# A change to a kernel

A Trainium2 kernel in raw Bass. Each change is traced through the code before it is run; then its result is given, and at the end why.

## The inputs

From the reference program:

~~~python
D_MODEL = 1024
BATCH = 1
SEQ = 1024
DEPTH = 2
GRID_W = 64
CTX_LEN = 256
CHUNK = 64
LN_EPS = 1e-5
GLA_WIDTH = D_MODEL // 2
GLA_HEADS = 4
GLA_DV = GLA_WIDTH // GLA_HEADS
GLA_DK = GLA_DV // 2
GLA_GATE_RANK = 16
GLA_GATE_NORM = 16.0
GLA_SIZES = (GLA_HEADS * GLA_DK, GLA_HEADS * GLA_DK, GLA_WIDTH, GLA_WIDTH, GLA_GATE_RANK, GLA_GATE_RANK)
GLA_COLS = sum(GLA_SIZES)
RWKV_WIDTH = D_MODEL // 2
RWKV_HEAD_DIM = 64
RWKV_HEADS = RWKV_WIDTH // RWKV_HEAD_DIM
RWKV_DECAY_RANK = 64
RWKV_ICLR_RANK = 64
RWKV_DECAY_SCALE = 0.6065306597
RWKV_GN_EPS = 64e-5
RWKV_SIZES = (RWKV_WIDTH, RWKV_WIDTH, RWKV_WIDTH, RWKV_WIDTH, RWKV_DECAY_RANK, RWKV_DECAY_RANK, RWKV_ICLR_RANK, RWKV_ICLR_RANK)
RWKV_COLS = sum(RWKV_SIZES)
EVEN_IN = GLA_COLS + RWKV_COLS
EVEN_OUT = GLA_WIDTH + RWKV_WIDTH
MLSTM_INNER = 2 * D_MODEL
MLSTM_HEADS = 4
MLSTM_DH = MLSTM_INNER // MLSTM_HEADS
QKV_BLOCK = 4
CONV_K = 3
kernel_name = 'hybrid_gla_rwkv7_mlstm_prefix_flow_block'
~~~

The reference program's inputs, by name, type and shape:

~~~text
x: float32 [1, 1024, 1024]
c: float32 [1, 1024]
ctx: float32 [1, 256, 1024]
c_ctx: float32 [1024]
mod_w: float32 [2, 1024, 3072]
mod_b: float32 [2, 3072]
ln_g: float32 [2, 1024]
ln_b: float32 [2, 1024]
e_w_in: float32 [1, 1024, 3872]
e_w_out: float32 [1, 1024, 1024]
gla_wa2_f: float32 [1, 16, 256]
gla_ba_f: float32 [1, 256]
gla_wa2_b: float32 [1, 16, 256]
gla_ba_b: float32 [1, 256]
gla_norm_g: float32 [1, 128]
rwkv_mu: float32 [1, 2304]
rwkv_w0_f: float32 [1, 512]
rwkv_ww2_f: float32 [1, 64, 512]
rwkv_w0_b: float32 [1, 512]
rwkv_ww2_b: float32 [1, 64, 512]
rwkv_a0_f: float32 [1, 512]
rwkv_wa2_f: float32 [1, 64, 512]
rwkv_a0_b: float32 [1, 512]
rwkv_wa2_b: float32 [1, 64, 512]
rwkv_k_k: float32 [1, 512]
rwkv_k_a: float32 [1, 512]
rwkv_r_k: float32 [1, 512]
rwkv_gn_g: float32 [1, 512]
rwkv_gn_b: float32 [1, 512]
o_w_in: float32 [1, 1024, 4096]
o_w_out: float32 [1, 2048, 1024]
ml_conv_w: float32 [1, 3, 3, 1, 2048]
ml_conv_b: float32 [1, 2048]
ml_wq: float32 [1, 512, 4, 4]
ml_wk: float32 [1, 512, 4, 4]
ml_wv: float32 [1, 512, 4, 4]
ml_wi_f: float32 [1, 6144, 4]
ml_bi_f: float32 [1, 4]
ml_wf_f: float32 [1, 6144, 4]
ml_bf_f: float32 [1, 4]
ml_wi_b: float32 [1, 6144, 4]
ml_bi_b: float32 [1, 4]
ml_wf_b: float32 [1, 6144, 4]
ml_bf_b: float32 [1, 4]
ml_norm_g: float32 [1, 2048]
ml_skip: float32 [1, 2048]
~~~

## The kernel

This version passes the check below. Parts that the changes do not touch are left out, as marked.

~~~python
from contextlib import ExitStack, contextmanager
import numpy as np
import concourse.bass as bass
from concourse import mybir
F32 = mybir.dt.float32
F32R = mybir.dt.float32r
I32 = mybir.dt.int32
ALU = mybir.AluOpType
ACT = mybir.ActivationFunctionType
P = 128
D = 1024
CTX = 256
SEQ = 1024
T = CTX + SEQ
KT = D // P
# ... lines 16 to 66 left out
def phase(nc, names):
    with ExitStack() as ctx:
        handles = [ctx.enter_context(nc.semaphore(n)) for n in names.split()]
        with nc.Block() as block:
            yield block, dict(zip(names.split(), handles))
# ... lines 72 to 74 left out
class Steps:
    def __init__(self, eng, sem):
        self.eng, self.sem, self.n = eng, sem, 0
# ... lines 78 to 81 left out
    def wait(self):
        self.eng.wait_ge(self.sem, self.n)
    def publish(self, ins, sem, value):
        ins.then_inc(sem, 1)
        self.eng.wait_ge(sem, value)
    def link(self, ins):
        self.add(ins)
        self.wait()
# ... lines 90 to 124 left out
def load_mod_bias(eng, A, modb, layer, sem):
    for g in range(GROUPS4):
        v = A.p["mod_b"][layer:layer + 1, g * GCOLS:(g + 1) * GCOLS]
        for i in range(2):
            eng.dma_start(modb[32 * g + i:32 * g + i + 1, :], v).then_inc(sem, 16)
def setup_phase(nc, A, G, xnat):
    with ExitStack() as ctx:
        def sb(n, s):
            return ctx.enter_context(nc.sbuf_tensor(n, s, F32))
# ... lines 134 to 141 left out
        sems = "consts x_in c_in c_ps rows_in zeroed modb_in w0 w1 w2 w3 w4 w5 w6 w7 cols cols_sb cond_sb mod_ps mod_row vec_ps vec_sb gate_ps gate_sb stored"
        with phase(nc, sems) as (block, s):
            w_in = [s[f"w{k}"] for k in range(KT)]
            tiles = [modw[:, k] for k in range(KT)]
            @block.sync
            def _(sp):
                sp.dma_start(G.cst[:], A.consts[:, 0:G.ends[0]]).then_inc(s["consts"], 16)
                for k in range(KT):
                    sp.dma_start(tiles[k], A.mod_w[0, k * P:(k + 1) * P, :]).then_inc(w_in[k], 16)
# ... lines 151 to 189 left out
            def _(pe):
# ... lines 191 to 194 left out
                for k in range(KT):
                    pe.wait_ge(w_in[k], 16)
                    last = mod_matmuls(pe, PS, 0, G.cond, tiles[k], k)
# ... lines 198 to 233 left out
def modulate_split(nc, G, layer, xnat, hi, lo, full, first_loads, n_first, first_high, first_low):
    PS = G.PS
    jobs = [(k, at, w) for k in range(KT) for at, w in ((0, CTX), (CTX, 512), (CTX + 512, 512))]
    with phase(nc, "w_in small_in turned taken hi_ok lo_dve lo_pool w_hi w_lo") as (block, s):
        def low_part(eng, n):
            k, at, w = jobs[n]
            eng.wait_ge(s["hi_ok"], n + 1)
            eng.tensor_tensor(lo[:, k, at:at + w], full[:, n % 4, 0:w], hi[:, k, at:at + w].bitcast(F32),
                              ALU.subtract).then_inc(s["lo_pool" if n % 2 else "lo_dve"], 1)
# ... lines 243 to 247 left out
        def _(pe):
            for n, (k, at, w) in enumerate(jobs):
                if n >= 4:
                    pe.wait_ge(s["taken"], n - 3)
# ... lines 252 to 255 left out
        def _(dve):
            for n, (k, at, w) in enumerate(jobs):
# ... lines 258 to 261 left out
                dve.tensor_scalar(full[:, n % 4, 0:w], PS[:, n % 4, 0:w], G.modc[:, layer, 8 + k, which:which + 1],
                                  G.modc[:, layer, k, which:which + 1], ALU.mult, ALU.add).then_inc(s["taken"], 1)
# ... lines 264 to 266 left out
        def _(act):
            for n, (k, at, w) in enumerate(jobs):
                act.wait_ge(s["taken"], n + 1)
# ... lines 270 to 300 left out
def shift_mix(dve, step, raw, out, keep, mus, done=None, value=0):
# ... lines 302 to 327 left out
def count(tiles, n):
    return tiles.index(n) + 1
def values_phase(nc, A, G, hi, lo, free, win, w, wh, wl, wvh, wvl, wlr):
# ... lines 331 to 335 left out
    sems = ("w_in0 w_in1 hi_ok lo_pool lr_ps lg_ok m_in0 m_in1 mod_k zeroed modb_in mod_row vec_ps vec_sb gate_ps gate_sb "
            "v_ps v_sb v_out0 v_out1 small step")
    with phase(nc, sems) as (block, s):
        w_in, m_in, v_out = [s["w_in0"], s["w_in1"]], [s["m_in0"], s["m_in1"]], [s["v_out0"], s["v_out1"]]
# ... lines 340 to 427 left out
        def _(pool):
            for q in (1, 2, 3):
                pool.wait_ge(s["hi_ok"], q)
                pool.tensor_tensor(wvl[:, :, part(q)], w[:, q % 2], wvh[:, :, part(q)].bitcast(F32), ALU.subtract).then_inc(s["lo_pool"], 1)
            pool.wait_ge(s["hi_ok"], 4)
            pool.tensor_tensor(wl[0][:], w[:, 0], wh[0][:].bitcast(F32), ALU.subtract).then_inc(s["lo_pool"], 1)
        @block.vector
        def _(dve):
            step = Steps(dve, s["step"])
# ... lines 437 to 446 left out
def project_phase(nc, A, G, xnat, hi, lo, LW, LA):
    win = A.p["e_w_in"][0].rearrange("(k p) n -> p k n", p=P)
    with ExitStack() as ctx:
        def sb(n, s, t=F32):
            return ctx.enter_context(nc.sbuf_tensor(n, s, t))
        free = xnat[:].rearrange("p c d -> p (c d)")
        w = sb("w_in0", [P, 2, KT, P])
# ... lines 454 to 456 left out
        with nc.sbuf_tensor("w_v_hi", [P, KT, 4 * P], F32R) as wvh, nc.sbuf_tensor("w_v_lo", [P, KT, 4 * P], F32R) as wvl, \
                nc.sbuf_tensor("w_lr", [P, KT, 32], F32) as wlr:
# ... lines 459 to 464 left out
            def first_low(pool):
                return pool.tensor_tensor(wvl[:, :, 0:P], w[:, 0], wvh[:, :, 0:P].bitcast(F32), ALU.subtract)
# ... lines 467 to 496 left out
        sems = ("w_in0 w_in1 hi_ok lo_ok prod evicted mixed posted stored0 stored1 step consts lr_in k_in r_in v_in "
                "pp_ps by_act by_dve sq_ok c_ok ln_ok root e_ok pl_ok ready0 ready1 rk_ok kh_ok st0 st1 st_pl st_bonus pstep half_ok")
        with phase(nc, sems) as (block, s):
            w_in, stored = [s["w_in0"], s["w_in1"]], [s["stored0"], s["stored1"]]
            ready, st = [s["ready0"], s["ready1"]], [s["st0"], s["st1"]]
            def made(eng, n):
                if n in POSTED0:
                    eng.wait_ge(s["posted"], count(POSTED0, n))
                elif n in MIXED0:
                    eng.wait_ge(s["mixed"], count(MIXED0, n))
                else:
                    eng.wait_ge(s["evicted"], n + 1)
            def slot_free(eng, n):
                m = STORED0.index(n)
                if m >= OUTS0:
                    eng.wait_ge(stored[m % OUTS0], 16 * (m // OUTS0))
            def in_memory(eng, n):
                m = STORED0.index(n)
                eng.wait_ge(stored[m % OUTS0], 16 * (m // OUTS0 + 1))
# ... lines 516 to 617 left out
            def _(act):
# ... lines 619 to 649 left out
                def prep(n):
# ... lines 651 to 655 left out
                    if k == 2:
# ... lines 657 to 659 left out
                        act.activation(khs, khs, ACT.Exp, scale=-0.5).then_inc(s["root"], 1)
# ... lines 661 to 682 left out
            def _(pool):
                for n in range(1, last + 1):
                    pool.wait_ge(s["hi_ok"], n)
                    pool.tensor_tensor(wl[n % 2][:], w[:, n % 2], wh[n % 2][:].bitcast(F32), ALU.subtract).then_inc(s["lo_ok"], 1)
            @block.vector
            def _(dve):
                step = Steps(dve, s["step"])
# ... lines 690 to 701 left out
                def link(ins):
                    prep_step.link(ins)
                def decay(p, d):
# ... lines 705 to 712 left out
                    dve.tensor_tensor(sg[d], rt[d], sg[d], ALU.subtract).then_inc(s["c_ok"], 1)
                def prep(n):
# ... lines 715 to 738 left out
                    if k == 2:
                        dve.wait_ge(s["root"], p + 1)
# ... lines 741 to 791 left out
def rwkv_units(nc, A, G):
    with ExitStack() as ctx:
        def sb(n, s):
            return ctx.enter_context(nc.sbuf_tensor(n, s, F32))
# ... lines 796 to 811 left out
        sems = (loads + " once zero bx_ps bx_sb kx_ps kx_sb rk_sb nat_ps nat_sb z_ps z_sb rel_st rel_in inv_ok zt_ok zu_st zt_st x_in y32_ps y32_sb "
# ... lines 813 to 829 left out
        with phase(nc, sems) as (block, s):
# ... lines 831 to 1155 left out
            def _(act):
# ... lines 1157 to 1194 left out
                def root(p, i):
# ... lines 1196 to 1206 left out
                def use_stage(n):
# ... lines 1208 to 1211 left out
                    for j, m in enumerate(half_chunks(n)):
# ... lines 1213 to 1217 left out
                        if p is not None and j >= 3:
                            root(p, j - 3)
                    if p is not None:
                        root(p, 2)
# ... lines 1222 to 1231 left out
                for i in range(3):
                    root(3, i)
# ... lines 1234 to 1257 left out
                step = Steps(dve, s["step"])
# ... lines 1259 to 1381 left out
def gla_prep(nc, A, G, B, g):
    with ExitStack() as ctx:
        def sb(n, s):
            return ctx.enter_context(nc.sbuf_tensor(fresh(G, n), s, F32))
# ... lines 1386 to 1390 left out
        sems = "zeroed lr_in qk_in gv_in prod act_out dve_out step act_step turned kn_sb"
        with phase(nc, sems) as (block, s):
# ... lines 1393 to 1448 left out
            def _(dve):
                step = Steps(dve, s["step"])
                out = Steps(dve, s["dve_out"])
                dve.memset(wa2[:], 0.0).then_inc(s["zeroed"], 1)
                for h in range(2):
                    dve.wait_ge(s["act_out"], after(ACT_GLA, f"l{h}"))
                    step.link(dve.scalar_tensor_tensor(x[:, h], x[:, h], 0.0, l[:, h], ALU.min, ALU.subtract))
# ... lines 1456 to 1460 left out
                    for d, q in enumerate(rows):
                        b3 = B.b[q, h].rearrange("p (c t) -> p c t", t=CH)
                        end = (CH - 1) * (1 - d)
                        last = dve.tensor_tensor(kd[q, h].rearrange("p (c t) -> p c t", t=CH), b3[:, :, end:end + 1].broadcast_to([64, NCH, CH]), b3,
                                                 ALU.subtract)
# ... lines 1466 to 1471 left out
def gla_scores(nc, A, G, B):
    with ExitStack() as ctx:
        def sb(n, s):
            return ctx.enter_context(nc.sbuf_tensor(fresh(G, n), s, F32))
# ... lines 1476 to 1478 left out
        groups = [(0, 4), (4, 4), (8, 2)]
# ... lines 1480 to 1483 left out
        with phase(nc, "dist away expd q_zero q_ok k_ok scored merged") as (block, s):
            def buffer_free(eng, lv, h):
                if lv >= 2:
                    eng.wait_ge(s["scored"], jobs.index((LEVELS[lv - 2], h, 2)) + 1)
            @block.tensor
            def _(pe):
                for n, (b, h, j) in enumerate(jobs):
# ... lines 1491 to 1496 left out
                    for i in range(groups[j][1]):
                        c = groups[j][0] + i
# ... lines 1499 to 1502 left out
            def merge_jobs(dve, level):
                for n, (b, h, j) in enumerate(jobs):
                    if b != level:
                        continue
                    c0, m = groups[j]
# ... lines 1508 to 1518 left out
            def _(dve):
                for lv, b in enumerate(LEVELS):
                    for h in range(2):
# ... lines 1522 to 1526 left out
                        dve.tensor_tensor(E[:, lv % 2, h].rearrange("p (n t) -> p n t", t=2 * b), blocks,
                                          blocks[:, :, b:b + 1].broadcast_to([P, T // (2 * b), 2 * b]), ALU.subtract).then_inc(s["dist"], 1)
# ... lines 1529 to 1564 left out
def gla_out(nc, A, G, B, g):
    with ExitStack() as ctx:
        def sb(n, s):
            return ctx.enter_context(nc.sbuf_tensor(fresh(G, n), s, F32))
# ... lines 1569 to 1572 left out
        with phase(nc, "zero outer state00 state01 state10 state11 o_ps o_sb squared var_ps ln_ok root step y_ok stored eps_ok") as (block, s):
            state = [[s["state00"], s["state01"]], [s["state10"], s["state11"]]]
            def cols(h, c):
                return PS[:, 3 * h + c // 4, (c % 4) * P:(c % 4 + 1) * P]
            @block.tensor
            def _(pe):
                for h in range(2):
                    for c in range(NCH):
                        last = pe.matmul(cols(h, c), B.KN[:, h, c], B.V[:, c, h * P:(h + 1) * P], start=True, stop=True)
                    last.then_inc(s["outer"], 1)
                pe.wait_ge(s["zero"], 4)
                for h in range(2):
                    for d in range(2):
                        pe.wait_ge(state[h][d], NCH - 1)
                    for c in range(NCH):
                        pe.matmul(cols(h, c), B.V[:, c, h * P:(h + 1) * P], B.A[:, c, h], start=True, stop=False)
                        last = pe.matmul(cols(h, c), S[:, h, c], B.qd[:, h, c * CH:c * CH + CH], start=False, stop=True)
                    last.then_inc(s["o_ps"], 1)
                for h in range(2):
                    pe.wait_ge(s["squared"], h + 1)
                    for off, m in PIECES:
                        last = pe.matmul(PS[:, 3 * h + off // 512, 0:m], G.c("ones"), sq[:, h, off:off + m], start=True, stop=True)
                    last.then_inc(s["var_ps"], 1)
            @block.scalar
            def _(act):
                for h in range(2):
                    act.wait_ge(s["o_sb"], h + 1)
                    act.activation(sq[:, h], o[:, h], ACT.Square).then_inc(s["squared"], 1)
                act.wait_ge(s["eps_ok"], 1)
                for h in range(2):
                    act.wait_ge(s["var_ps"], h + 1)
                    act.activation(sq[:, h], flat(PS, 3 * h), ACT.Ln, scale=1.0 / P, bias=eps[:]).then_inc(s["ln_ok"], 1)
                for h in range(2):
                    act.wait_ge(s["ln_ok"], h + 1)
                    act.activation(sq[:, h], sq[:, h], ACT.Exp, scale=-0.5).then_inc(s["root"], 1)
            @block.vector
            def _(dve):
                step = Steps(dve, s["step"])
                dve.memset(eps[:], EPS_LN).then_inc(s["eps_ok"], 1)
                for h in range(2):
                    for d in range(2):
                        dve.memset(S[64 * d:64 * d + 64, h, ORDER[d][0]], 0.0).then_inc(s["zero"], 1)
                dve.wait_ge(s["zero"], 4)
                dve.wait_ge(s["outer"], 2)
                for n in range(NCH - 1):
                    for h in range(2):
                        for d in range(2):
                            q = slice(64 * d, 64 * d + 64)
                            c, c1 = ORDER[d][n], ORDER[d][n + 1]
                            if n:
                                dve.wait_ge(state[h][d], n)
                            dve.scalar_tensor_tensor(S[q, h, c1], S[q, h, c], B.tot[q, h, c:c + 1], cols(h, c)[q],
                                                     ALU.mult, ALU.add).then_inc(state[h][d], 1)
                for h in range(2):
                    dve.wait_ge(s["o_ps"], h + 1)
                    dve.tensor_copy(o[:, h], flat(PS, 3 * h)).then_inc(s["o_sb"], 1)
                for h in range(2):
                    dve.wait_ge(s["root"], h + 1)
                    step.link(dve.scalar_tensor_tensor(o[:, h], o[:, h], G.vc[:, V_GNG:V_GNG + 1], sq[:, h], ALU.mult, ALU.mult))
                    dve.tensor_tensor(o[:, h], o[:, h], B.sG[:, h], ALU.mult).then_inc(s["y_ok"], 1)
            @block.sync
            def _(sp):
                for h in range(2):
                    sp.wait_ge(s["y_ok"], h + 1)
                    sp.dma_start(A.yT_d[bass.ds(g * 2 + h, 1)].rearrange("o p t -> p (o t)"), o[:, h]).then_inc(s["stored"], 16)
                sp.wait_ge(s["stored"], 32)
OUT_GROUPS = [(4, 4, 2), (4, 2, 2)]
YRING = 3
def out_phase(nc, A, G, layer, yT_d, w_out, n_k, tiles, x_of, xnew, store):
    with ExitStack() as ctx:
        def sb(n, s, t=F32):
            return ctx.enter_context(nc.sbuf_tensor(f"{n}{layer}", s, t))
        w = sb("w_out", [P, 2, D])
        wh, wl = sb("w_out_hi", [P, n_k, D], F32R), sb("w_out_lo", [P, n_k, D], F32R)
        y = sb("y_in", [P, YRING, 4 * P])
        yh, yl = sb("y_in_hi", [P, YRING, 4 * P], F32R), sb("y_in_lo", [P, YRING, 4 * P], F32R)
        x = sb("x_res", [P, 3, D])
        n_gate = 2 if layer == 0 else 1
        gate, ln = sb("gate_row", [P, n_gate, D]), sb("ln_row", [P, 2, D])
        r = sb("resid", [P, 4, D])
        st = sb("stats", [P, 2, 2, 6])
        mv, rstd = sb("mean_var", [P, 2, 2]), sb("rstd", [P, 2, 2])
        eps = sb("eps_ln", [P, 1])
# ... lines 1656 to 1662 stand in the diff
            n = k - 2
            return starts[g - 1] + n if g and 0 <= n < groups[g - 1] else None
# ... lines 1665 to 1670 stand in the diff
                    i = g * n_k + k
                    if i >= YRING:
                        sp.wait_ge(s["yh_ok"], i - YRING + 1)
                        sp.wait_ge(s["yl_ok"], i - YRING + 1)
                    t = slice(starts[g] * P, (starts[g] + groups[g]) * P)
                    sp.dma_start(y[:, i % YRING, 0:groups[g] * P], yT_d[k][:, t]).then_inc(y_in[i % YRING], 16)
                def finish(n):
                    sp.wait_ge(s["added"], n + 1)
                    sp.dma_start(store(tiles[n]), xnew[:, n % ring]).then_inc(stored[n % 2], 16)
                    if n + 3 < len(tiles):
                        sp.wait_ge(s["summed"], n + 1)
                        sp.dma_start(x[:, n % 3], x_of(tiles[n + 3])).then_inc(x_in[n % 3], 16)
                for g in range(len(groups)):
                    for k in range(n_k):
                        if g == 0:
                            if k >= 2:
                                sp.wait_ge(s["wh_ok"], k - 1)
                                sp.wait_ge(s["wl_ok"], k - 1)
                            sp.dma_start(w[:, k % 2], w_out[k * P:(k + 1) * P, :]).then_inc(w_in[k % 2], 16)
                        load_y(g, k)
                        if g == 0 and k == 3:
                            sp.dma_start(gate[:], A.gates_d[2 * layer:2 * layer + n_gate].rearrange("g p n -> p g n")).then_inc(s["row_in"], 16)
                            for i, v in enumerate(("ln_g", "ln_b")):
                                sp.dma_start(ln[:, i], A.p[v][layer:layer + 1, :].broadcast_to([P, D])).then_inc(s["row_in"], 16)
                            for n in range(3):
                                sp.dma_start(x[:, n], x_of(tiles[n])).then_inc(x_in[n], 16)
                        if late(g, k - 2) is not None:
                            finish(late(g, k - 2))
                for n in range(starts[-1], len(tiles)):
                    finish(n)
                for i in range(2):
                    sp.wait_ge(stored[i], 16 * (len(tiles) // 2))
            @block.tensor
            def _(pe):
                for g, m in enumerate(groups):
                    for k in range(n_k):
                        i = g * n_k + k
                        if g == 0:
                            pe.wait_ge(s["wh_ok"], k + 1)
                            pe.wait_ge(s["wl_ok"], k + 1)
                        pe.wait_ge(s["yh_ok"], i + 1)
                        pe.wait_ge(s["yl_ok"], i + 1)
                        for j in range(m):
                            n = starts[g] + j
                            if k == 0 and n >= 4:
                                pe.wait_ge(s["taken"], n - 3)
                            t = slice(j * P, j * P + P)
                            for h in range(2):
                                out, c = PS[:, 2 * (n % 4) + h, :], slice(512 * h, 512 * h + 512)
                                pe.matmul(out, yh[:, i % YRING, t], wh[:, k, c], start=(k == 0), stop=False)
                                pe.matmul(out, yh[:, i % YRING, t], wl[:, k, c], start=False, stop=False)
                                last = pe.matmul(out, yl[:, i % YRING, t], wh[:, k, c], start=False, stop=(k == n_k - 1))
                        last.then_inc(s["used"], 1)
# ... lines 1724 to 1737 stand in the diff
                        dve.wait_ge(s["row_in"], 48)
# ... lines 1739 to 1745 stand in the diff
                    i, rn = n % 2, r[:, n % 4]
                    dve.wait_ge(s["taken"], n + 1)
                    dve.wait_ge(x_in[n % 3], 16 * (n // 3 + 1))
                    step.publish(dve.scalar_tensor_tensor(rn, x[:, n % 3], ALPHA, rn, ALU.mult, ALU.add), s["summed"], n + 1)
                    for h in range(2):
                        step.add(dve.bn_stats(st[:, i, h], rn[:, 512 * h:512 * h + 512]))
                    step.wait()
# ... lines 1753 to 1766 stand in the diff
                            norm(late(g, k))
                take(len(groups) - 1)
                for n in range(starts[-1], len(tiles)):
                    norm(n)
            @block.scalar
            def _(act):
                def high(g, k):
                    i = g * n_k + k
                    m = groups[g] * P
                    if g == 0:
                        act.wait_ge(w_in[k % 2], 16 * (k // 2 + 1))
                        act.activation(wh[:, k], w[:, k % 2], ACT.Copy).then_inc(s["wh_ok"], 1)
                    act.wait_ge(y_in[i % YRING], 16 * (i // YRING + 1))
                    if i >= YRING:
                        act.wait_ge(s["used"], i - YRING + 1)
                        act.wait_ge(s["yl_ok"], i - YRING + 1)
                    act.activation(yh[:, i % YRING, 0:m], y[:, i % YRING, 0:m], ACT.Copy).then_inc(s["yh_ok"], 1)
# ... lines 1784 to 1790 stand in the diff
                    for k in range(n_k):
                        high(g, k)
                        if late(g, k) is not None:
                            root(late(g, k))
                for n in range(starts[-1], len(tiles)):
                    root(n)
            @block.gpsimd
            def _(pool):
# ... lines 1799 to 1810 stand in the diff
    with ExitStack() as ctx:
        def sb(n, s, t=F32):
            return ctx.enter_context(nc.sbuf_tensor(n, s, t))
        free = B.xnew[:].rearrange("p c d -> p (c d)")
        sizes = np.cumsum([0, 4 * KT * P, 2 * T, 2 * SEQ, T]).tolist()
        w, v, sz, acc = (free[:, a:b] for a, b in zip(sizes, sizes[1:]))
        w = w.rearrange("p (i j k n) -> p i j k n", i=2, j=2, k=KT)
        v = v.rearrange("p (i c n) -> p i c n", i=2, c=NCH)
        sz = sz.rearrange("p (i t) -> p i t", i=2)
        wh = [sb(f"w_in1_hi{i}", [P, 2, KT, P], F32R) for i in range(2)]
        wl = [sb(f"w_in1_lo{i}", [P, 2, KT, P], F32R) for i in range(2)]
        cols = sb("tile_cols", [P, TILES, TILE_PARAMS])
        wqkv = sb("wqkv", [P, TILES, 3, 4])
        wg = sb("w_gates", [P, TILES, 3, 4, 4])
        BD, BDT = sb("BD", [P, 2, 3, P]), sb("BDT", [P, 2, 3, P])
        BQK = sb("BQK", [P, 2, P])
        WG = sb("WG", [P, 2, 2, 32])
        xm, xc = sb("xm", [P, 2, T]), sb("xc", [P, 2, T])
        padl, padc = sb("padl", [P, ROWS + 2, PADW]), sb("padc", [P, CTX + 2])
        q = sb("q_out", [P, 2, SEQ])
        PS = G.PS
        win = A.p["o_w_in"][0].rearrange("(k p) n -> p k n", p=P)
        def load_w(sp, r, t, sem):
            for j in range(2):
                sp.dma_start(w[:, t % 2, j], win[:, :, bass.ds(r * (TILES * P) + (t * P + j * INNER), P)]).then_inc(sem, 16)
        def load_maps(eng, r, sem):
            for t in range(TILES):
                at = r * (TILES * P) + t * P
                for j, n in enumerate(("ml_wq", "ml_wk", "ml_wv")):
                    eng.dma_start(wqkv[:, t, j], A.p[n][0].rearrange("j c d -> (j c) d")[bass.ds(at, P)]).then_inc(sem, 16)
                for j, n in enumerate(("ml_wi_f", "ml_wf_f", "ml_wi_b", "ml_wf_b")):
                    src = A.p[n][0].rearrange("(a r) h -> r a h", a=3)
                    eng.dma_start(wg[:, t, :, j], src[bass.ds(at, P)]).then_inc(sem, 16)
        def load_cols(eng, r, sem):
            eng.dma_start(cols[:], A.cols1_d[bass.ds(r * TILES, TILES)].rearrange("i p j -> p i j")).then_inc(sem, 16)
        def high_part(eng, i, src=None):
            return eng.activation(wh[i][:], w[:, i] if src is None else src, ACT.Copy)
        def low_part(eng, i, src=None):
            return eng.tensor_tensor(wl[i][:], w[:, i] if src is None else src, wh[i][:].bitcast(F32), ALU.subtract)
        w_first = q[:].rearrange("p i t -> p (i t)").rearrange("p (j k n) -> p j k n", j=2, k=KT)
        def first_loads(sp, sem, small):
            for j in range(2):
                sp.dma_start(w_first[:, j], win[:, :, j * INNER:j * INNER + P]).then_inc(sem, 16)
            load_maps(sp, 0, small)
            load_cols(sp, 0, small)
            return 7 * TILES + 1
        full = xm[:].rearrange("p i t -> p (i t)")[:, 0:4 * 512].rearrange("p (i t) -> p i t", i=4)
        modulate_split(nc, G, 1, B.xnew, G.hT_hi, G.hT_lo, full, first_loads, 2,
                       lambda act: high_part(act, 0, w_first), lambda pool: low_part(pool, 0, w_first))
        with phase(nc, "zero w_in") as (block, s):
            @block.sync
            def _(sp):
                load_w(sp, 0, 1, s["w_in"])
                sp.wait_ge(s["w_in"], 32)
            @block.vector
            def _(dve):
                dve.memset(B.gates[:], 0.0)
                dve.memset(padl[:].rearrange("p a b -> p (a b)"), 0.0)
                dve.memset(padc[:], 0.0)
                dve.memset(WG[:], 0.0).then_inc(s["zero"], 1)
        def head_round(r, more):
            n_w = TILES + (2 if more else 0)
            sems = ("cols_in w_in0 w_in1 hi_ok lo_ok small_in bd_ok bdt_ps bdt_sb fold_ps fold_sb bqk_sb xm_ps xm_sb padded "
                    "z_ps z_sb conv_ok xc_ok q_ps q_sb v_ps v_sb gate_ps gate_sb step stored0 stored1")
            with phase(nc, sems) as (block, s):
                w_in, stored = [s["w_in0"], s["w_in1"]], [s["stored0"], s["stored1"]]
                @block.sync
                def _(sp):
                    def dst(x, t):
                        return x[bass.ds(r * TILES + t, 1)].rearrange("o p t -> p (o t)")
                    for t in range(TILES):
                        if t + 2 < n_w:
                            if t:
                                sp.wait_ge(s["hi_ok"], t)
                                sp.wait_ge(s["lo_ok"], t)
                            load_w(sp, r, t + 2, w_in[t % 2])
                        sp.wait_ge(s["z_sb"], t + 1)
                        sp.dma_start(dst(B.sz_d, t), sz[:, t % 2]).then_inc(stored[t % 2], 16)
                        sp.wait_ge(s["v_sb"], 3 * t + 3)
                        sp.dma_start(B.v_d[bass.ds(r * TILES + t, 1)].rearrange("o p c n -> p (o c) n"), v[:, t % 2]).then_inc(stored[t % 2], 16)
# ... lines 1891 to 2019 left out
                    step = Steps(dve, s["step"])
# ... lines 2021 to 2063 left out
def mlstm_gates(nc, A, G, B):
    with ExitStack() as ctx:
        def sb(n, s):
            return ctx.enter_context(nc.sbuf_tensor(n, s, F32))
# ... lines 2068 to 2074 left out
        with phase(nc, "zero rows_in bias_in x_ok l_ok step rows_ok turned0 turned1 cols_ok stored act_step") as (block, s):
# ... lines 2076 to 2098 left out
            def _(dve):
                step = Steps(dve, s["step"])
# ... lines 2101 to 2111 left out
                step.link(dve.scalar_tensor_tensor(l[:], x[:], 0.0, l[:], ALU.min, ALU.subtract))
                for d in range(2):
# ... lines 2114 to 2121 left out
                    step.link(dve.tensor_tensor(a[r], x[r], F_[r], ALU.subtract))
                    scan(M[r], a[r], a[r], -3e38, ALU.max, ALU.max)
                    step.link(dve.scalar_tensor_tensor(m[r], F_[r], -1.0, M[r], ALU.mult, ALU.subtract))
# ... lines 2125 to 2141 left out
TQ = SEQ // P
VCOL = [0, P, 2 * P + 2, 3 * P + 2]
SEEN = NCH + CTXCH + 1
def mlstm_heads(nc, A, G, B):
# ... lines 2146 to 2149 left out
    groups = [(0, 4), (4, 4), (8, 2)]
    with ExitStack() as ctx:
        def sb(n, s, t=F32):
            return ctx.enter_context(nc.sbuf_tensor(n, s, t))
# ... lines 2154 to 2166 left out
        st, mv, rs = sb("h_stats", [P, 2, 6]), sb("h_mv", [P, TQ, 2]), sb("h_rstd", [P, 2, TQ])
# ... lines 2168 to 2177 left out
        with phase(nc, "ones_ok in_ok") as (block, s):
            @block.vector
            def _(dve):
                ones = G.c("ones")[:, 0:2 * NCH].rearrange("p (c n) -> p c n", n=2)
                dve.tensor_copy(VH[:, :, 2 * P:2 * P + 2], ones)
                dve.tensor_tensor(VL[:, :, 2 * P:2 * P + 2], ones, ones, ALU.subtract)
# ... lines 2184 to 2189 left out
        def head_round(h, more):
            sems = ("cols_in qk_in v_in0 v_in1 v_hi v_lo w_hi w_lo row_in skip_in scored weighted d_ok diag_ok floor_ok av_ps av_sb mean_ok root normed "
                    "turned skip_ok y_half y_ok step stored taken")
            with phase(nc, sems) as (block, s):
                v_in = [s["v_in0"], s["v_in1"]]
                @block.sync
                def _(sp):
# ... lines 2197 to 2210 left out
                    if more:
                        sp.wait_ge(s["row_in"], 32)
# ... lines 2213 to 2215 left out
                def _(pe):
                    def scores(i):
                        for g, (j0, m) in enumerate(groups):
# ... lines 2219 to 2226 left out
                    def turn(half):
                        pe.wait_ge(s["normed"], 4 * half + 4)
# ... lines 2229 to 2259 left out
                def _(act):
                    def root(half):
                        act.wait_ge(s["mean_ok"], 4 * half + 4)
                        t = slice(4 * half, 4 * half + 4)
                        act.activation(rs[:, 0, t], mv[:, t, 1], ACT.Sqrt, bias=eps[:]).then_inc(s["root"], 1)
# ... lines 2265 to 2287 left out
                    root(0)
                    if more:
                        act.wait_ge(s["floor_ok"], 1)
                        act.wait_ge(s["d_ok"], TQ)
                        load_rows(act, h + 1, s["row_in"])
                    high(TQ - 1)
                    root(1)
                @block.gpsimd
                def _(pool):
                    for i in range(TQ):
# ... lines 2298 to 2300 left out
                        pool.tensor_tensor(WL[i % 2][:], W[:, i % 2], WH[i % 2][:].bitcast(F32), ALU.subtract).then_inc(s["w_lo"], 1)
                @block.vector
                def _(dve):
                    step = Steps(dve, s["step"])
# ... lines 2305 to 2315 left out
                    def weigh(i):
                        c = i + CTXCH
                        dve.wait_ge(s["d_ok"], i + 1)
                        for g, (j0, m) in enumerate(groups):
# ... lines 2320 to 2333 left out
                    def collect(i):
# ... lines 2335 to 2357 left out
                        dve.bn_aggr(mv[:, i], st[:, i % 2]).then_inc(s["mean_ok"], 1)
                    def normalize(half):
                        t = slice(4 * half, 4 * half + 4)
                        dve.wait_ge(s["root"], half + 1)
                        step.link(dve.reciprocal(rs[:, 0, t], rs[:, 0, t]))
                        step.link(dve.scalar_tensor_tensor(rs[:, 1, t], mv[:, t, 0], -1.0, rs[:, 0, t], ALU.mult, ALU.mult))
                        for i in range(4 * half, 4 * half + 4):
                            dve.tensor_scalar(H[:, i], H[:, i], rs[:, 0, i:i + 1], rs[:, 1, i:i + 1], ALU.mult, ALU.add).then_inc(s["normed"], 1)
# ... lines 2366 to 2375 left out
                    for kt in range(4):
                        q = slice(VCOL[kt], VCOL[kt] + P)
                        dve.wait_ge(s["v_hi"], kt + 1)
                        dve.tensor_tensor(VL[:, :, q], vraw[:, kt % 2], VH[:, :, q].bitcast(F32), ALU.subtract).then_inc(s["v_lo"], 1)
# ... lines 2380 to 2397 left out
def build(nc, inputs, out):
# ... lines 2399 to 2415 left out
    with ExitStack() as ctx:
        def sb(n, s):
            return ctx.enter_context(nc.sbuf_tensor(n, s, F32))
# ... lines 2419 to 2434 left out
        with nc.sbuf_tensor("cst_rwkv", [P, G.ends[2] - G.ends[1]], F32) as G.cst_rwkv:
            with nc.sbuf_tensor("LW", [P, T], F32) as LW, nc.sbuf_tensor("LA", [P, T], F32) as LA:
                with nc.sbuf_tensor("cond", [P, KT, 32], F32) as G.cond, nc.sbuf_tensor("xnat", [P, NCH, D], F32) as xnat:
                    setup_phase(nc, A, G, xnat)
                    with nc.sbuf_tensor("h0_hi", [P, KT, T], F32R) as hi, nc.sbuf_tensor("h0_lo", [P, KT, T], F32R) as lo:
# ... lines 2440 to 2442 left out
        with ExitStack() as c1:
            xnew = c1.enter_context(nc.sbuf_tensor("xnew", [P, NCH, D], F32))
            def x_of(t):
                return (A.ctx if t < CTXCH else A.x)[0, (t % CTXCH if t < CTXCH else t - CTXCH) * P:][:P]
            out_phase(nc, A, G, 0, A.yT_d, A.p["e_w_out"][0], KT, list(range(NCH)), x_of, xnew, lambda t: A.x1_d[t])
            G.hT_hi, G.hT_lo = (c1.enter_context(nc.sbuf_tensor(n, [P, KT, T], F32R)) for n in ("hT_hi", "hT_lo"))
            B.xnew = xnew
            layer1_inputs(nc, A, G, B, scratch)
        mlstm_heads(nc, A, G, B)
        with nc.sbuf_tensor("xlast", [P, 2, D], F32) as xlast:
            out_phase(nc, A, G, 1, B.y_d, A.p["o_w_out"][0], NT1, list(range(CTXCH, NCH)), lambda t: A.x1_d[t], xlast,
                      lambda t: out[0, (t - CTXCH) * P:(t - CTXCH + 1) * P, :])
def layer1_inputs(nc, A, G, B, scratch):
# ... lines 2456 to 2460 left out
    with nc.sbuf_tensor("gates1", [P, LRT], F32) as gates:
# ... lines 2462 to 2471 left out
def gla_layer(nc, A, G):
    with ExitStack() as c2:
        def sb2(n, s):
            return c2.enter_context(nc.sbuf_tensor(n, s, F32))
# ... lines 2476 to 2507 left out
~~~

## The check

Each version is built for the chip and then run in the instruction-level simulator with its race detector on. The run must end, and the outputs must be finite and agree with the reference within bounds. A version can fail by a data race, a semaphore race, a deadlock, NaN or inf, wrong values, a read of memory that it has not written, or a refusal by the build. The simulator fills memory that was never written with NaN and refuses most reads of bytes that still belong to an earlier tile.

## Change 1, to the kernel above

~~~diff
--- before.py
+++ after.py
@@ -1656,7 +1656,7 @@
         PS = G.PS
         groups = OUT_GROUPS[layer]
         starts = [sum(groups[:g]) for g in range(len(groups))]
-        sems = ("y_in0 y_in1 y_in2 w_in0 w_in1 wh_ok wl_ok yh_ok yl_ok row_in x_in0 x_in1 x_in2 used taken summed mean_ok root normed scaled added "
+        sems = ("y_in0 y_in1 y_in2 w_in0 w_in1 wh_ok wl_ok yh_ok yl_ok row_in x_in0 x_in1 x_in2 used taken summed mean_ok root added "
                 "stored0 stored1 step eps_ok")
         ring = 2 if layer else len(tiles)
         def late(g, k):
@@ -1665,6 +1665,14 @@
         with phase(nc, sems) as (block, s):
             stored, w_in = [s["stored0"], s["stored1"]], [s["w_in0"], s["w_in1"]]
             y_in, x_in = [s["y_in0"], s["y_in1"], s["y_in2"]], [s["x_in0"], s["x_in1"], s["x_in2"]]
+            def low(eng, g, k):
+                i = g * n_k + k
+                m = groups[g] * P
+                eng.wait_ge(s["yh_ok"], i + 1)
+                if i >= YRING:
+                    eng.wait_ge(s["used"], i - YRING + 1)
+                eng.tensor_tensor(yl[:, i % YRING, 0:m], y[:, i % YRING, 0:m], yh[:, i % YRING, 0:m].bitcast(F32),
+                                  ALU.subtract).then_inc(s["yl_ok"], 1)
             @block.sync
             def _(sp):
                 def load_y(g, k):
@@ -1724,14 +1732,6 @@
             @block.vector
             def _(dve):
                 step = Steps(dve, s["step"])
-                def low(g, k):
-                    i = g * n_k + k
-                    m = groups[g] * P
-                    dve.wait_ge(s["yh_ok"], i + 1)
-                    if i >= YRING:
-                        dve.wait_ge(s["used"], i - YRING + 1)
-                    dve.tensor_tensor(yl[:, i % YRING, 0:m], y[:, i % YRING, 0:m], yh[:, i % YRING, 0:m].bitcast(F32),
-                                      ALU.subtract).then_inc(s["yl_ok"], 1)
                 def take(g):
                     dve.wait_ge(s["used"], (g + 1) * n_k)
                     if g == 0:
@@ -1739,7 +1739,7 @@
                     for n in range(starts[g], starts[g] + groups[g]):
                         gt = gate[:, 1 if (layer == 0 and tiles[n] < CTXCH) else 0]
                         if n >= 4:
-                            dve.wait_ge(s["normed"], n - 3)
+                            dve.wait_ge(s["added"], n - 3)
                         dve.tensor_tensor(r[:, n % 4], PS[:, 2 * (n % 4):2 * (n % 4) + 2, :].rearrange("p a b -> p (a b)"), gt,
                                           ALU.mult).then_inc(s["taken"], 1)
                 def norm(n):
@@ -1753,14 +1753,15 @@
                     step.publish(dve.bn_aggr(mv[:, i], st[:, i].rearrange("p a b -> p (a b)")), s["mean_ok"], n + 1)
                     dve.wait_ge(s["root"], n + 1)
                     step.link(dve.reciprocal(rstd[:, i, 0:1], rstd[:, i, 0:1]))
-                    step.link(dve.scalar_tensor_tensor(rstd[:, i, 1:2], mv[:, i, 0:1], -1.0, rstd[:, i, 0:1], ALU.mult, ALU.mult))
                     if n >= ring:
                         dve.wait_ge(stored[n % 2], 16 * (n // 2))
-                    dve.tensor_scalar(xnew[:, n % ring], rn, rstd[:, i, 0:1], rstd[:, i, 1:2], ALU.mult, ALU.add).then_inc(s["normed"], 1)
+                    step.link(dve.scalar_tensor_tensor(rn, rn, mv[:, i, 0:1], ln[:, 0], ALU.subtract, ALU.mult))
+                    dve.scalar_tensor_tensor(xnew[:, n % ring], rn, rstd[:, i, 0:1], ln[:, 1], ALU.mult, ALU.add).then_inc(s["added"], 1)
                 dve.memset(eps[:], EPS_LN).then_inc(s["eps_ok"], 1)
                 for g in range(len(groups)):
                     for k in range(n_k):
-                        low(g, k)
+                        if g == 0:
+                            low(dve, g, k)
                         if g and k == 1:
                             take(g - 1)
                         if late(g, k) is not None:
@@ -1784,7 +1785,7 @@
                 def root(n):
                     act.wait_ge(s["mean_ok"], n + 1)
                     if n >= 2:
-                        act.wait_ge(s["normed"], n - 1)
+                        act.wait_ge(s["added"], n - 1)
                     act.activation(rstd[:, n % 2, 0:1], mv[:, n % 2, 1:2], ACT.Sqrt, bias=eps[:]).then_inc(s["root"], 1)
                 act.wait_ge(s["eps_ok"], 1)
                 for g in range(len(groups)):
@@ -1799,12 +1800,9 @@
                 for k in range(n_k):
                     pool.wait_ge(s["wh_ok"], k + 1)
                     pool.tensor_tensor(wl[:, k], w[:, k % 2], wh[:, k].bitcast(F32), ALU.subtract).then_inc(s["wl_ok"], 1)
-                pool.wait_ge(s["row_in"], 48)
-                for n in range(len(tiles)):
-                    pool.wait_ge(s["normed"], n + 1)
-                    pool.tensor_tensor(xnew[:, n % ring], xnew[:, n % ring], ln[:, 0], ALU.mult).then_inc(s["scaled"], 1)
-                    pool.wait_ge(s["scaled"], n + 1)
-                    pool.tensor_tensor(xnew[:, n % ring], xnew[:, n % ring], ln[:, 1], ALU.add).then_inc(s["added"], 1)
+                for g in range(1, len(groups)):
+                    for k in range(n_k):
+                        low(pool, g, k)
 PADW = GRID_W + 2
 def mlstm_inputs(nc, A, G, B):
     TILES = NT1 // HEADS1
~~~

### Trace

1. The diff, hunk by hunk.
 - `sems`: drops `normed` and `scaled`.
 - New shared `low(eng, g, k)`: same body as the removed DVE one. It writes `yl`, reads `y` and `yh`, waits `yh_ok` and `used`, increments `yl_ok`.
 - The DVE-local `low` is removed.
 - `take`: the reuse wait on `r` moves from `normed` to `added`.
 - `norm`: drops the `rstd[:, i, 1:2]` write and the `tensor_scalar`. It adds a linked in-place op on `rn` with `mv` and `ln[:, 0]`, then a final op into `xnew` with `rstd` and `ln[:, 1]`, incrementing `added`.
 - DVE main loop: `low` only when `g == 0`.
 - `root`: reuse wait on `rstd` moves from `normed` to `added`.
 - Pool: loses its `row_in` wait and the scale/add loop, and gains `low(pool, g, k)` for g from 1.

2. Names. The removed names `normed` and `scaled` have no remaining uses in the printed code of `out_phase`: `finish` already waits on `added`, and `take` and `root` now do as well. No dangling key is seen.

3. Arithmetic of `norm`. The old result was x·r − mean·r, then times `ln_g`, plus `ln_b`. The new one is `(rn - mean) * ln[:, 0]`, then `rn * rstd + ln[:, 1]`. These are the same value, with scalars `mv[:, i, 0:1]` and `rstd[:, i, 0:1]` of shape [P, 1], both fp32. All operands are SBUF tensors over 128 partitions, so VectorE may take them.

4. Does `ln` arrive before DVE reads it? Pool's `pool.wait_ge(s["row_in"], 48)` is gone. DVE has `dve.wait_ge(s["row_in"], 48)` under `if g == 0:` in `take(0)`. Three DMAs (gate, `ln_g`, `ln_b`) give 48, so it means all three landed. `take(0)` runs at g=1, k=1, and the first `norm` at `late(1, 2)` = 0 comes later on the same queue. Covered.

5. Same-engine hazards inside `norm`. The Trainium skill's page on VectorE says the drain does not make a same-engine read-after-write safe. The reciprocal is linked, and the write of `rn` is linked before the final op reads it. `mean_ok` is published by `bn_aggr`, whose `publish` waits. The `summed` publish likewise precedes `bn_stats`. Nothing is left loose.

6. Reuse of `r`, `rstd`, `mv`. For n=4, `take` waits `added >= 1`, and the final op of tile 0 is the last reader of `r[:, 0]`. For n=2, `root` waits `added >= 1`; tile 0's last read of `rstd[:, 0]` is that same op. For n=7, `take` waits 4 and `root` waits 6. All hold.

7. Could the `added` waits deadlock? In layer 0 the groups are (4, 4, 2). `take(1)` runs at g=2, k=1 and needs `added` up to 4. Tiles 0 to 3 are normalised at g=1, k=2..5, before it on the same queue. In layer 1, (4, 2, 2): `take(1)` needs 1 and 2, `take(2)` needs 3 and 4, all from g=1. `stored` in layer 1: norm(2) waits for tile 0's store, and SP reaches `finish(0)` at g=1, k=4, after `load_y(1, 4)`, which needs `yl_ok >= n_k + 2`. Pool now supplies that without waiting on DVE's norm. No cycle appears.

8. `xnew` readers. SP's `finish(n)` waits `added >= n + 1`, now incremented by the op that writes `xnew`. With `ring` 2, DVE waits `stored[n % 2]` before the write. Fine.

9. Now `yl_ok`, which has two producers: DVE for i = 0..n_k−1, Pool for i from n_k. Its consumers count it as a single sequence: PE waits `yl_ok >= i + 1`, while SP and ScalarE wait `yl_ok >= i - YRING + 1`. Is Pool's first increment ordered after DVE's last one?

10. Layer 0, n_k = 8 (KT). Pool's first `low(pool, 1, 0)` has i=8. It waits `yh_ok >= 9` and `used >= 6`. Before it, Pool only waits on `wh_ok` and makes `wl`. What lies behind these waits:
 - `used >= 6`: PE finished i=5, having waited `yl_ok >= 6`. That covers DVE's i=0..5.
 - `yh_ok >= 9`: ScalarE's `high(1, 0)` waited `used >= 6`, `yl_ok >= 6` and the `y_in` of load 8.
 - Load 8: SP waited `yh_ok >= 6` and `yl_ok >= 6`.

 Every chain reaches only DVE increments 1 to 6. Increments 7 (i=6) and 8 (i=7) are in none of them.

11. Might DVE's i=6 and i=7 be held ahead by something else? DVE `low(0, 6)` waits `yh_ok >= 7`, `used >= 4`; `low(0, 7)` waits `yh_ok >= 8`, `used >= 5`. These say when DVE may start, not that it has finished. ScalarE makes `yh` for 6, 7 and 8 without asking for `yl_ok` above 6. So Pool's increment for i=8 may land while DVE's i=6 or i=7 is outstanding.

12. What that does. With DVE's six increments plus Pool's one, `yl_ok` is 7, and PE's wait for i=6 (`yl_ok >= 7`) passes on Pool's increment. Slot 6 % 3 = 0 of `yl` then need not have been written by DVE. With DVE at seven, PE's `yl_ok >= 8` for i=7 can be met the same way. SP's load 9 (i=9) waits `yl_ok >= 7` before overwriting `y` slot 0, which DVE's i=6 reads. So a wait can be met by different increments, with a data hazard behind it.

13. Is it likely to be harmless in time? On a usual schedule DVE is idle during g=0 and finishes i=7 before PE finishes i=5 and ScalarE makes `yh` 8, so the values may well come out right. But that is timing, not order: the engines synchronise only through semaphores, as the Trainium skill's architecture page says. The code elsewhere keeps such pairs apart, for instance `s["lo_pool" if n % 2 else "lo_dve"]`.

14. The other data of the moved op. `yl` slot 8 % 3 = 2 was last read by PE at i=5, covered by `used >= 6`. The `y` and `yh` slots are covered by `yh_ok >= 9`. Within g≥1 Pool alone increments, in order. Pool may read SBUF and touches no PSUM here. So the fault is confined to the hand-over between engines at i=n_k.

15. Weighing. The LayerNorm rewrite, the `row_in` move and the `added` waits hold. The hand-over of `yl_ok` from DVE to Pool leaves DVE's last two increments unordered with Pool's first, and PE's waits for i=6 and i=7 can be met by either. A race detector following semaphore order should meet this in the first `out_phase`, regardless of whether the values survive. The unordered access to `yl` and `y` is the consequence, so a data-race report is the second candidate. The forecast is a semaphore race on `yl_ok`.

Verdict before the run: it fails with a semaphore race (chance of passing: 8 in 100).

### Result

The version failed with a semaphore race.

~~~text
SemaphoreRace: Pool (I-15008) increments semaphore 173:yl_ok from 8 to 9 and is not ordered after SP (I-14026)'s wait for it >= 7, which can be met by DVE (I-14677) (incremented it to 7) and also by this update: on hardware the wait may pass after either.
~~~

## Trying a fix

Step 12 found it: the message's wait for `yl_ok` >= 7 is SP's for load 9, DVE's increment to 7 is `low(0, 6)`, and Pool's 8 to 9 is `low(pool, 1, 0)`. Pool needs one wait for all `n_k` DVE increments before adding its own.

~~~diff
--- before.py
+++ after.py
@@ -1801,4 +1801,5 @@
                     pool.wait_ge(s["wh_ok"], k + 1)
                     pool.tensor_tensor(wl[:, k], w[:, k % 2], wh[:, k].bitcast(F32), ALU.subtract).then_inc(s["wl_ok"], 1)
+                pool.wait_ge(s["yl_ok"], n_k)
                 for g in range(1, len(groups)):
                     for k in range(n_k):
~~~

Until Pool passes the new wait only DVE increments `yl_ok`, so every Pool increment follows all `n_k` of DVE's, and so every increment that a wait at or below `n_k` counts. Later waits count Pool's increments in queue order. Both layers are served. Deadlock is unlikely: DVE's group-0 `low` calls need only `yh_ok` and `used`, and Pool has made every `wl` first. The remaining risk is a hidden fault in the rewritten `norm`. Chance of passing: 90 in 100.

The patched version passed the check.

The run confirms that one wait before Pool's loop removes the reported race and that the check then passes in both `out_phase` calls; the patched version was not run on a chip. The patch cures the fault: Pool's increments now come after all the increments that the waits up to `n_k` count, which is one of the two orders that make sharing `yl_ok` safe. It gives up a possible overlap, since Pool's `low` for i = `n_k` can no longer start before DVE finishes i = `n_k` - 1. The rest of the change stays.

## Why change 1 failed

A wait for at least a count is safe from an increment it did not count when that increment is ordered after the wait, or after the increments it counted. Pool's first increment had neither order. In the passing kernel DVE made every `yl_ok` increment on one queue, which protected all these waits.

On hardware the results could be wrong. Engines synchronise only through semaphores, so SP may refill `y` slot 0 while DVE's i = 6 still reads it, and PE may use `yl` slot 0 while it still holds the low part of i = 3. Whether data would actually be corrupted was not tested.

The trace in hindsight. The forecast was right, and steps 10 to 12 decided it. One step is false: step 13 says "DVE is idle during g=0", but DVE runs eight `low` operations there, under `if g == 0:`. Its timing claim was a guess; the message's "8 to 9" fits it for this run, since all eight DVE increments had landed. That count also settles that the report came from the first `out_phase`, as step 15 expected. The unordered access to `y` and `yl` was not reported separately. The patched version passed with the rewritten `norm` and the moved `added` waits unchanged.

To carry over. When part of a loop moves to another engine and both halves increment one counting semaphore, check that the second engine's first increment is ordered after every wait meant to be met by the first engine's increments, or after those increments themselves, as the repair's wait makes it; or give each engine its own semaphore.
